# Transformer block with attention, gated convolution branch and gated feed-forward layer

A Trainium2 kernel in Tile, and a series of changes to it. Each change is traced through the code, then its result is given.

The input and the weights are each split into a rounded float32r part and a remainder, and TensorE forms the projections from three products in PSUM. The main loop runs 40 units, eight for each of five column chunks; `feed` prepares weight pieces of 1024 columns ahead of it in eight slots per part. Each unit begins with `step()`, which resumes the generators put into `tasks` by `spawn`, so the rotary embedding, attention scores, gate and spectral convolution are issued between the matmuls. The waits between instructions follow from the tiles' access history, and `keep_order` holds each engine to the order in which the code issues its instructions. After the loop come the attention output, the convolution's normalisation, the output projection and the feed-forward layer, part of which uses seven-product matrix multiplication.

## The inputs

The reference program's inputs, by name, type and shape:

~~~text
x: float32 [1, 256, 1024]
norm1_g: float32 [1, 1024]
w_in: float32 [1, 1024, 2560]
glu_b: float32 [1, 1024]
q_norm_g: float32 [1, 64]
k_norm_g: float32 [1, 64]
dw_w: float32 [1, 31, 512]
dw_b: float32 [1, 512]
conv_ln_g: float32 [1, 512]
conv_ln_b: float32 [1, 512]
w_out: float32 [1, 1024, 1024]
norm2_g: float32 [1, 1024]
w_gate: float32 [1, 1024, 2816]
w_up: float32 [1, 1024, 2816]
w_down: float32 [1, 2816, 1024]
~~~

## The kernel

This version passes the check below. Parts that the changes do not touch are left out, as marked.

~~~python
from contextlib import ExitStack
import numpy as np
import concourse.bass as bass
import concourse.tile as tile
from concourse import mybir
F32 = mybir.dt.float32
F32R = mybir.dt.float32r
I32 = mybir.dt.int32
BF16 = mybir.dt.bfloat16
AF = mybir.ActivationFunctionType
ALU = mybir.AluOpType
AX = mybir.AxisListType
P = 128
D = 1024
T = 256
NT = T // P
KT = D // P
W = 512
H = 8
HD = 64
FF = 2816
NF = FF // P
TAPS = 31
EPS = 1e-6
LAGS = TAPS - 1
NB = 47
BW = 2048
PIECE = 1024
TAIL = 4 * LAGS
WARM = 15
WGT = 8
LEAD = 4
EXP_WAIT = (0, 0, 0, 0, 2, 1, 2, 2)
NORM = (1, 1, 3, 1, 0, 3, 2, 2)
PT_WAIT = (8, 4, 4, 8)
S_STEP = 3
HEAD = (2, 0, 1, 2, 5, 2, 3, 3)
P_BUFS = 7
U_AHEAD = (14, 15, 16, 16, 16, 17, 17, 18, 18, 18, 19, 19, 19, 20, 20, 22)
HF_WAIT = 0
E_WAIT = 1
HL_WAIT = 3
THIRD = 0
UA_WAIT = 1
Y_WAIT = 1
Y_POOL = ()
VS_LATE = 0
LFEED = 0
HS = 0
LN_WAIT = 3
NORM_WAIT = 4
CG_STEP = 8
SQ_STEP = 9
SPECTRA = 21
PW_GAP = 3
K_GAP = 1
Q_GAP = 2
QT_WAIT = 3
KT_WAIT = 4
S_WAIT = 4
GLU0_WAIT = 3
L1 = 6
L2 = 31
X_ROUND = (0, 1, 2)
SS_WAIT = 2
OUT_LATE = 6
PAIRS = "FFFPFFFFFFP"
FAST = [p for p in range(NF // 2) if PAIRS[p] == "F"]
PLAIN = [p for p in range(NF // 2) if PAIRS[p] == "P"]
DOWN = 72
SOONER = 4
BEHIND = {SOONER: 0, 75: 70, 78: 72, 81: 75, 82: 78, 83: 78, 86: 80, 89: 83, 92: 86, 95: 89, 98: 92, 101: 97}
BY_DMA = [*range(45, 64, 3), 74, *(j for j in BEHIND if j > SOONER)]
FAR = 46
SUMS = {66: 0, 69: 1}
FORMS_LATE = 11
def _round12(a):
    i = np.ascontiguousarray(a, np.float32).view(np.uint32).astype(np.uint64)
    i = (i + 0x7FF + ((i >> 12) & 1)) & ~np.uint64(0xFFF)
    return i.astype(np.uint32).view(np.float32)
def _parts(a):
    hi = _round12(a)
    return np.stack([hi, a - hi], 1)
def _turned(a):
    return np.concatenate([a[:P + 1], a[:P:-1]], 0)
def _constants():
    def waves(n, t):
        ang = 2 * np.pi * ((t[:, None] * (2 * np.arange(n // 2) + 1)[None, :]) % (2 * n)) / (2 * n)
        return np.cos(ang), -np.sin(ang)
    row = np.arange(P)
    c, _ = waves(T, row)
# ... lines 92 to 96 left out
    tail = np.concatenate([ir, -ir, ii, ii], 1).T / LAGS * (row < LAGS)
    tail = np.concatenate([tail, (row == 0)[None], np.zeros((P - TAIL - 1, P))], 0)
    inv = _parts(np.concatenate([c.T * 2 / T, s.T * 2 / T, tail], 1).astype(np.float32))
    lag = TAPS - 1 - np.arange(TAPS)
# ... lines 101 to 106 left out
    out = {"fwd": fwd, "inv": inv, "taps": taps}
    at = _turned(np.arange(T))
    tri = [np.where(b[None, :] <= b[:, None], 0.0, -1e30) for b in (at[:P], at[P:])]
    out["mask"] = np.concatenate([tri[0], np.zeros((P, P)), tri[1]], 1).astype(np.float32)
    out["ident"] = np.eye(P, dtype=np.float32)
    return out
def _rotation():
    freq = np.power(np.float32(10000.0), -np.arange(0, HD, 2, dtype=np.float32) / np.float32(HD)).astype(np.float32)
    ang = np.arange(T, dtype=np.float32)[:, None] * freq[None, :]
    cos, sin = np.cos(ang.astype(np.float64)), np.sin(ang.astype(np.float64))
    tab = np.concatenate([cos, cos, -sin, sin], 1).astype(np.float32)
    return _turned(tab).reshape(NT, P, 2 * HD).transpose(1, 0, 2)
def keep_order(nc, tc):
    info = lambda: mybir.DependencyInfo(mybir.DependencyClass.NoSync, mybir.DependencyReason.DATA)
    last = {}
    for ins in list(nc.cur_bb.bb.instructions):
        if not hasattr(ins, "engine") or type(ins).__name__.startswith("BassTile"):
            continue
        if ins.engine in last:
            tc.add_manual_dep(ins, last[ins.engine].name, info(), reason="order")
        last[ins.engine] = ins
def build(nc, tc, t):
    with ExitStack() as ctx:
        _build(nc, tc, t, ctx)
    keep_order(nc, tc)
def _build(nc, tc, t, ctx):
    pool = lambda name, bufs=1, **kw: ctx.enter_context(tc.tile_pool(name=name, bufs=bufs, **kw))
# ... lines 134 to 141 left out
    early = early_ctx.enter_context(tc.tile_pool(name="early", bufs=1))
    turn_of = [0]
    def mm_bank(name, cols=512, at=None):
        if at is None:
            at = turn_of[0]
            turn_of[0] = (at + 1) % 4
        return psum.tile([P, cols], F32, name=name, tag=f"mm{at}")
    def t_bank(name, tag="t"):
        return psum.tile([P, 512], F32, name=name, tag=tag, bufs=2)
    def work(name, tag, bufs, shape=(P, W), dt=F32):
        return early.tile(list(shape), dt, name=name, tag=tag, bufs=bufs)
    def load(pl, name, shape, eng=nc.sync, **kw):
        tl = pl.tile(shape, F32, name="c_" + name, **kw)
        eng.dma_start(tl, t[name])
        return tl
# ... lines 157 to 159 left out
    def spawn(gen, wait=0):
        tasks.append([now[0] + wait, gen])
    def step():
        for task in list(tasks):
            while task in tasks and task[0] <= now[0]:
                try:
                    task[0] = now[0] + next(task[1])
                except StopIteration:
                    tasks.remove(task)
        now[0] += 1
    blocks, pieces = {}, {}
    homes_of = {}
    def load_block(where, between=None):
        i = len(blocks) + 2
        if i > NB or i == NB and where != homes_of[NB - 4]:
            return
        pl, tag = where
        r = pl.tile([P, BW], F32, name=f"raw{i}", tag=tag)
        blocks[i], homes_of[i] = r, where
        if i == NB:
            nc.sync.dma_start(r.rearrange("p (i d) -> p i d", i=NT), ffn["kept"])
            return
        if between:
            between()
        n = PIECE if between else 0
        nc.sync.dma_start(r[:, n:], t["w"][i - 2][:, n:])
    def split(dst, src, eng):
        nc.scalar.activation(dst[0], src, AF.Copy)
        eng.tensor_tensor(dst[1], src, dst[0].bitcast(F32), op=ALU.subtract)
    def new_piece():
        j = turns[len(pieces)]
        z = places.index(min(places))
        places[z] = j
        pieces[j] = [wgt.tile([P, PIECE], F32R, name=f"w{s}{j}", tag=f"w{s}{z}") for s in "hl"]
        i, a = divmod(j * PIECE, BW)
        if j >= DOWN:
            return pieces[j], down_piece(*down[j - DOWN]), j
        return pieces[j], blocks[i][:, a:a + PIECE] if i > 1 and j != SOONER else None, j
    def low_part(dst, src, by_dma=False):
        if by_dma:
            nc.scalar.activation(dst[1], dst[0].bitcast(F32), AF.Copy, scale=-1.0)
            nc.gpsimd.dma_start(dst[1], src.bitcast(F32R), accum_op=ALU.add)
        else:
            nc.vector.tensor_tensor(dst[1], src, dst[0].bitcast(F32), op=ALU.subtract)
# ... lines 204 to 208 left out
    def add_up(q):
        if q not in wsums:
            w = blocks[DOWN // 2 + FAST[q]]
            u = wsums[q] = keep.tile([P, 4 * W], F32, name=f"t{q}", tag="big_" + "hl"[q % 2])
            nc.vector.tensor_tensor(u[:, 0:2 * W], w[:, 0:2 * W], w[:, W:3 * W], op=ALU.add)
            nc.vector.tensor_tensor(u[:, 2 * W:3 * W], u[:, 0:W], w[:, 2 * W:3 * W], op=ALU.add)
            nc.vector.tensor_tensor(u[:, 3 * W:], u[:, 2 * W:3 * W], w[:, 3 * W:], op=ALU.add)
    def down_piece(p, a):
        w = blocks[DOWN // 2 + p]
        if p in PLAIN:
            return w[:, a * PIECE:(a + 1) * PIECE]
        if a == 0:
            return w[:, 2 * W:]
        add_up(FAST.index(p))
        return wsums[FAST.index(p)][:, (2 * a - 2) * W:2 * a * W]
    def home(j):
        i, a = divmod(j * PIECE, BW)
        if j >= DOWN:
            p, a = down[j - DOWN]
            if a and p in FAST:
                return None
            i, a = DOWN // 2 + p, (a if p in PLAIN else 1) * PIECE
        return t["w"][i - 2][:, a:a + PIECE]
    def single(q):
        i = DOWN // 2 + FAST[q]
        if q == len(FAST) - 1:
            nc.scalar.activation(b11[q % 3][0], blocks[i][:, 0:W], AF.Copy)
            low_part(b11[q % 3], t["w"][i - 2][:, 0:W], True)
            return
        split(b11[q % 3], blocks[i][:, 0:W], nc.vector)
        load_block(homes_of[i])
    def feed(upto, more=1):
        last = DOWN + len(down) - 1
        while len(pieces) <= min(upto + more, last):
            dst, src, j = new_piece()
            nc.scalar.activation(dst[0], src, AF.Copy)
            if j in BY_DMA:
                low_part(dst, home(j) or src, True)
            waiting.append((dst, src, j))
            waiting.sort(key=lambda w: w[2])
        while waiting and waiting[0][2] <= upto:
            dst, src, j = waiting.pop(0)
            if j not in BY_DMA:
                low_part(dst, src)
            if j < DOWN and j % 2:
                load_block(homes_of[j // 2])
            elif j >= DOWN and down[j - DOWN][0] in FAST[2:-1] and down[j - DOWN][1] == 0:
                single(FAST.index(down[j - DOWN][0]))
            elif j >= DOWN and down[j - DOWN][0] in PLAIN and down[j - DOWN][1]:
                load_block(homes_of[DOWN // 2 + down[j - DOWN][0]])
    def wtile(col, width):
        j, c = divmod(col, PIECE)
        return [p[:, c:c + width] for p in pieces[j]]
    def mm2(jobs, first, last):
        seen, left = set(), {}
        for z, *_ in jobs:
            left[z] = left.get(z, 0) + 1
        for z, out, w, both in jobs:
            left[z] -= 1
            nc.tensor.matmul(out.rearrange("p (a q) -> p a q", a=2), w[0], both, start=z in first and z not in seen,
                             stop=False)
            nc.tensor.matmul(out[:, 0:T], w[1], both[:, 0, :], start=False, stop=z in last and left[z] == 0)
            seen.add(z)
    def halves(out, bank, side):
        nc.scalar.activation(side, bank[:, T:], AF.Copy)
        nc.vector.tensor_tensor(out, bank[:, 0:T], side, op=ALU.add)
    def mm3(out, lhs, rhs, start, stop):
        nc.tensor.matmul(out, lhs[0], rhs[0], start=start, stop=False)
        nc.tensor.matmul(out, lhs[1], rhs[0], start=False, stop=False)
        nc.tensor.matmul(out, lhs[0], rhs[1], start=False, stop=stop)
    def mm3s(out, pairs):
        ops = [(l[a], r[0]) for l, r in pairs for a in range(2)] + [(l[0], r[1]) for l, r in pairs]
        for a, (l, r) in enumerate(ops):
            nc.tensor.matmul(out, l, r, start=a == 0, stop=a == len(ops) - 1)
    def seed(y, v):
        nc.vector.tensor_scalar(y.bitcast(I32), v.bitcast(I32), -0.5, 0x5F3759DF, op0=ALU.mult, op1=ALU.add)
    def newton(y, v, a):
        for _ in range(3):
            nc.gpsimd.tensor_tensor(a, y, y, op=ALU.mult)
            nc.gpsimd.tensor_tensor(a, a, v, op=ALU.mult)
            nc.gpsimd.tensor_scalar(a, a, -0.5, 1.5, op0=ALU.mult, op1=ALU.add)
            nc.gpsimd.tensor_tensor(y, y, a, op=ALU.mult)
    def rsqrt(pl, v, n, name):
        y = pl.tile([P, n], F32, name=name)
        a = pl.tile([P, n], F32, name=name + "a")
        seed(y, v)
        for _ in range(3):
            nc.vector.scalar_tensor_tensor(a, y, -0.5, y, op0=ALU.mult, op1=ALU.mult)
            nc.vector.tensor_tensor(a, a, v, op=ALU.mult)
            nc.vector.scalar_tensor_tensor(y, a, 1.5, y, op0=ALU.add, op1=ALU.mult)
        return y
    r_bc = keep.tile([P, T], F32, name="r_bc")
    ones = nc.const_aps.tensor(1.0, [P, T], BF16)
    one = nc.const_aps.tensor(1.0, [P, 1], F32)
    table = const.tile([P, 1], F32, name="table")
    nc.scalar.activation(table, one, AF.Sigmoid)
    firsts = [raw.tile([P, BW], F32, name=f"first{j}", tag=f"raw{j}") for j in range(KT // 2)]
    at = 0
    def load_first(to):
        nonlocal at
        n = P * to.shape[1]
        nc.sync.dma_start(to, t["first"][at:at + n].rearrange("(p c) -> p c", p=P))
        at += n
    g1_here = firsts[0][:, 0:KT]
    xT, w0, w1 = [], [], []
    for kt in range(KT):
        r, o = firsts[kt // 2], kt % 2 * (W + T) + (KT if kt < 2 else 0)
        load_first(r[:, o if kt else 0:o + W + T])
        xT.append(r[:, o:o + T])
        w0.append(r[:, o + T:o + T + W])
        if kt < 2:
            w1.append(firsts[1 + kt][:, BW - W:])
            load_first(w1[kt])
    g1 = const.tile([P, KT], F32, name="c_g1")
    nc.gpsimd.tensor_copy(g1, g1_here)
    warm = t_bank("warm")
    for _ in range(WARM):
        nc.tensor.matmul(warm[:, 0:T], ones[:, 0:P], ones, start=True, stop=True)
    xh = keep.tile([P, KT, T], F32R, name="xh", tag="big_h")
    xl = keep.tile([P, KT, T], F32R, name="xl", tag="big_l")
    def split_x(kt):
        g = (g1 if kt else g1_here)[:, kt:kt + 1]
        if kt in X_ROUND:
            nc.vector.tensor_scalar(xh[:, kt, :], xT[kt], g, None, op0=ALU.mult)
        else:
            nc.scalar.activation(xh[:, kt, :], xT[kt], AF.Copy, scale=g)
        yield
        nc.vector.scalar_tensor_tensor(xl[:, kt, :], xT[kt], g, xh[:, kt, :].bitcast(F32),
                                       op0=ALU.mult, op1=ALU.subtract)
        yield
    def split_w(dst, src, parts):
        for a in parts:
            nc.scalar.activation(dst[0][:, a], src[:, a], AF.Copy)
        yield
        for a in parts:
            nc.vector.tensor_tensor(dst[1][:, a], src[:, a], dst[0][:, a].bitcast(F32), op=ALU.subtract)
        yield
    in_two, in_one = (slice(0, T), slice(T, W)), (slice(0, W),)
    xtok = []
    def load_xtok(i):
        xtok.append(early.tile([P, D], F32, name=f"xtok{i}", tag=("hh", "hl")[i]))
        nc.sync.dma_start(xtok[i], t["xtok"][i])
    other = None
    for kt in range(KT):
        if kt % 2 == 0:
            dst, _, _ = new_piece()
            if not kt:
                other, _, _ = new_piece()
        sl = slice(kt % 2 * W, kt % 2 * W + W)
        both = [split_x(kt), split_w([p[:, sl] for p in dst], w0[kt], in_one if kt else in_two)]
        for _ in range(2):
            for s in both:
                next(s)
        if kt < 2:
            for _ in split_w([p[:, sl] for p in other], w1[kt], in_one):
                pass
        if kt == 1:
            turn = early.tile([P, NT + 2, 2 * HD], F32, name="turn")
            load_block((raw, "raw0"), lambda: nc.sync.dma_start(turn, t["turn"]))
            rope, gqk = turn[:, 0:NT], turn[:, NT:]
        elif kt == 3:
            load_block((raw, "raw1"))
            load_xtok(0)
        elif kt == 5:
            load_xtok(1)
            load_block((raw, "raw2"))
    ident = load(const, "ident", [P, P])
    load_block((raw, "raw3"))
    taps = load(early, "taps", [96, 2 * P + TAIL], tag="Y", bufs=3)
    dwr = early.tile([96, W], F32, name="dwr", tag="Y", bufs=3)
    nc.sync.dma_start(dwr, t["dw_w"])
    mask = load(early, "mask", [P, 3 * P])
    G = {}
    spans = ((0, P), (P, P), (2 * P, TAIL))
    spl = (slice(0, P), slice(P, 3 * P))
    v = early.tile([P, NT + 2 * NT * H], F32, name="v")
    c = early.tile([P, NT + 2 * NT * H], F32, name="c")
    ca = early.tile([P, NT + 2 * NT * H], F32, name="ca")
    v1e = early.tile([P, NT], F32, name="v1e")
    nk = NT * H
    early_part, late_part = slice(0, nk + NT), slice(nk + NT, None)
    by_head = lambda a: {1: a[:, 0:nk].rearrange("p (i h) -> p i h", i=NT),
                         0: a[:, late_part].rearrange("p (i h) -> p i h", i=NT)}
    mq, cqk, rstd1 = by_head(v), by_head(c), c[:, nk:nk + NT]
    sums = early.tile([P, NT, 2], F32, name="sums1")
    cg = early.tile([P, 2, NT, 2 * HD], F32, name="cg")
    def tables_task():
        nc.vector.tensor_tensor(cg, rope[:, None].to_broadcast([P, 2, NT, 2 * HD]),
                                gqk[:, :, None, :].to_broadcast([P, 2, NT, 2 * HD]), op=ALU.mult)
        yield SQ_STEP - CG_STEP
        sq = early.tile([P, NT, W], F32, name="sqx", tag="sg")
        for i in range(NT):
            for a in range(2):
                nc.scalar.activation(sq[:, a], xtok[i][:, a * W:(a + 1) * W], AF.Square, accum_out=sums[:, i, a:a + 1])
        x = v[:, nk:nk + NT]
        nc.gpsimd.tensor_tensor(x, sums[:, :, 0], sums[:, :, 1], op=ALU.add)
        nc.gpsimd.tensor_scalar(x, x, 1.0 / D, EPS, op0=ALU.mult, op1=ALU.add)
        nc.gpsimd.tensor_scalar(v1e, x, EPS, None, op0=ALU.mult)
        yield 2
        G["glub"] = load(early, "rows", [P, 3, W])
        G["cols"] = load(const, "cols", [P, 18])
        G["keep"], G["minus"] = G["cols"][:, 16:17], G["cols"][:, 17:18]
    def spectra_task():
        tapr = early.tile([96, 2 * P + TAIL], F32R, name="tapr")
        nc.scalar.activation(tapr, taps, AF.Copy)
        dws = early.tile([96, W], F32R, name="dws")
        nc.scalar.activation(dws, dwr, AF.Copy)
        nc.vector.tensor_tensor(dws[32:64, :], dwr[32:64, :], dws[32:64, :].bitcast(F32), op=ALU.subtract)
        yield PW_GAP
        Ws = G["Ws"] = early.tile([P, 3, W], F32, name="Ws")
        for j, (o, n) in enumerate(spans):
            b = t_bank(f"pw{j}")
            nc.tensor.matmul(b[:n, :], tapr[:, o:o + n], dws, start=True, stop=True)
            nc.scalar.activation(Ws[:n, j, :], b[:n, :], AF.Copy)
            yield 1
        Y = G["Y"] = [work(f"Y{j}", "Y", 3) for j in range(3)]
        nc.sync.dma_start(Y[2][TAIL:TAIL + 1, :], t["dw_b"])
    def rope_half(bank, z, i, name):
        hw = HD // 2
        p3 = heads3(bank)
        t1, t2 = (work(f"{name}t{a}{i}", "tmp", 6) for a in "12")
        t23 = heads3(t2)
        tab = lambda a, b: cg[:, z, i, None, a:b].to_broadcast([P, H, b - a])
        nc.vector.tensor_tensor(heads3(t1), p3, tab(0, HD), op=ALU.mult)
        nc.vector.tensor_tensor(t23[:, :, :hw], p3[:, :, hw:], tab(HD, HD + hw), op=ALU.mult)
        nc.vector.tensor_tensor(t23[:, :, hw:], p3[:, :, :hw], tab(HD + hw, 2 * HD), op=ALU.mult)
        sq = work(f"{name}sq{i}", "sq", 2)
        nc.scalar.activation(sq, bank, AF.Square)
        (nc.gpsimd if z else nc.vector).tensor_tensor(t1, t1, t2, op=ALU.add)
        return t1, lambda: nc.vector.tensor_reduce(mq[z][:, i, :], heads3(sq), axis=AX.X, op=ALU.add)
    def root(part):
        seed(c[:, part], v[:, part])
        newton(c[:, part], v[:, part], ca[:, part])
    def mean_square(z):
        for i in range(NT):
            nc.vector.tensor_scalar(mq[z][:, i, :], mq[z][:, i, :], 1.0 / HD, v1e[:, i:i + 1], op0=ALU.mult, op1=ALU.add)
    def k_task(banks):
        kr, totals = [], []
        for i in range(NT):
            t1, total = rope_half(banks[i], 1, i, "k")
            kr.append(t1)
            totals.append(total)
            yield K_GAP
        G["kr"] = kr
        for total in totals:
            total()
        mean_square(1)
        root(early_part)
    def transposed(rs, dst, name):
        for i in range(NT):
            b = t_bank(f"{name}T{i}").rearrange("p (a q) -> p a q", a=4)
            for a in range(4):
                nc.tensor.transpose(b[:, a, :], rs[i][:, a * P:(a + 1) * P], ident)
            nc.scalar.activation(dst[:, :, i * P:(i + 1) * P], b, AF.Copy)
        yield 1
    def first_norm():
        nc.vector.tensor_reduce(v[:, 0:NT], sums, axis=AX.X, op=ALU.add)
        nc.vector.tensor_scalar(v[:, 0:NT], v[:, 0:NT], 1.0 / D, EPS, op0=ALU.mult, op1=ALU.add)
        G["v1e"] = early.tile([P, NT], F32, name="v1e")
        nc.vector.tensor_scalar(G["v1e"], v[:, 0:NT], EPS, None, op0=ALU.mult)
    def q_task(banks):
        kqT = keep.tile([P, 2, 4, T], F32, name="kqT", tag="x2T")
        G["kT"], G["qT"] = kqT[:, 0], kqT[:, 1]
        qr, totals = [], []
        for i in range(NT):
            t1, total = rope_half(banks[i], 0, i, "q")
            totals.append(total)
            qr.append(t1)
            if i == 0:
                yield Q_GAP
        spawn(transposed(qr, G["qT"], "q"), QT_WAIT)
        yield 1
        for i in range(NT):
            r3 = heads3(G["kr"][i])
            nc.vector.tensor_tensor(r3, r3, cqk[1][:, i, :, None].to_broadcast([P, H, HD]), op=ALU.mult)
        spawn(transposed(G["kr"], G["kT"], "k"), KT_WAIT)
        yield 1
        for total in totals:
            total()
        mean_square(0)
        root(late_part)
        G["scq"] = early.tile([P, NT, H], F32, name="scq")
        nc.gpsimd.tensor_scalar(G["scq"], cqk[0], HD ** -0.5, None, op0=ALU.mult)
        for name, shape in (("fwd", [P, 2, 2 * P + TAIL]), ("inv", [P, 2, 3 * P])):
            tl = early.tile(shape, F32R, name=name)
            nc.gpsimd.dma_start(tl, t[name])
            G[name] = (tl[:, 0], tl[:, 1])
        yield S_WAIT
        G["sums"] = early.tile([P, NT, H], F32, name="sums")
        G["pT"], G["behind"] = [None] * H, []
        spawn(score_task(), S_STEP)
    def score_task():
        wide = [mm_bank(f"S{a}", at=(turn_of[0] + a) % 4) for a in range(2)]
        late = [t_bank(f"S{4 + a}", "t") for a in range(2)]
        half = [t_bank(f"S{2 + a}", "s") for a in range(2)]
        first, second = slice(0, P), slice(P, 3 * P)
        places = []
        for a in range(2):
            for full, o in ((wide[a], 0), (late[a], T)):
                places.append((a + (4 if o else 0), (full[:, first], full[:, second])))
                places.append((a + (6 if o else 2), (full[:, 3 * P:], half[a][:, o:o + T])))
        places = dict(places)
        for j in range(H // 2):
            for i, (q, k) in enumerate(((first, first), (slice(P, T), slice(0, T)))):
                for a in range(2):
                    rows = slice(a * HD, (a + 1) * HD)
                    nc.tensor.matmul(places[2 * j + a][i], G["qT"][rows, j, q], G["kT"][rows, j, k],
                                     start=True, stop=True)
        for h in range(H):
# ... lines 518 to 550 left out
    def turn_p(h, p):
        b = t_bank(f"pT{h}", "s" if h > 5 else "t")
        for a in range(3):
            nc.tensor.transpose(b[:, a * P:(a + 1) * P], p[:, a * P:(a + 1) * P], ident)
        G["pT"][h] = work(f"pTs{h}", f"pTs{h}", 1, shape=(P, 3 * P))
        nc.scalar.activation(G["pT"][h], b[:, 0:3 * P], AF.Copy)
    def gate_task(banks):
        G["sg"] = early.tile([P, NT, W], F32, name="sgt", tag="sg")
        us = []
        for i in range(NT):
            u = work(f"ug{i}", "tmp", 6)
            nc.vector.scalar_tensor_tensor(u, banks[i], rstd1[:, i:i + 1], G["glub"][:, 1, :], op0=ALU.mult, op1=ALU.add)
            us.append(u)
        yield 2
        for i in range(NT):
            nc.scalar.activation(G["sg"][:, i, :], us[i], AF.Sigmoid)
        nc.scalar.activation(table, one, AF.Exp)
    def conv_task(banks):
        hh = early.tile([P, 3, W], F32R, name="hh", tag="hh")
        hl = early.tile([P, 3, W], F32R, name="hl", tag="hl")
        us = []
        for i in range(NT):
            u = work(f"ua{i}", "tmp", 6)
            nc.vector.scalar_tensor_tensor(u, banks[i], rstd1[:, i:i + 1], G["glub"][:, 0, :], op0=ALU.mult, op1=ALU.add)
            nc.vector.tensor_tensor(u, u, G["sg"][:, i, :], op=ALU.mult)
            us.append(u)
# ... lines 577 to 580 left out
        nc.vector.scalar_tensor_tensor(ue, us[1], G["minus"], us[0], op0=ALU.mult, op1=ALU.add)
        if HS == 1:
            nc.scalar.activation(hh[:, 2, :], us[1], AF.Copy)
        nc.scalar.activation(hh[:, 0, :], ue, AF.Copy)
        if HS == 2:
            yield 0
        nc.vector.scalar_tensor_tensor(uo, us[0], G["keep"], us[1], op0=ALU.mult, op1=ALU.add)
        nc.scalar.activation(hh[:, 1, :], uo, AF.Copy)
        if HS != 1:
            nc.scalar.activation(hh[:, 2, :], us[1], AF.Copy)
        yield HL_WAIT
        for j, u in enumerate((ue, uo, us[1])):
            nc.vector.tensor_tensor(hl[:, j, :], u, hh[:, j, :].bitcast(F32), op=ALU.subtract)
        yield HF_WAIT
        fwd = G["fwd"]
        hf = []
        def spectrum(j):
            n, o = spans[j][1], j * P
            b = mm_bank(f"hf{j}")
            mm3(b[:n, :], [f[:, o:o + n] for f in fwd], (hh[:, j, :], hl[:, j, :]), True, True)
            hf.append(b)
        for j in range(2):
            spectrum(j)
        yield Y_WAIT
        Ws, Y = G["Ws"], G["Y"]
        def combine(j):
            pa, pb = (work(f"y{a}{j}", "tmp", 6) for a in "ab")
            nc.vector.tensor_tensor(pa, hf[0], Ws[:, j, :], op=ALU.mult)
            nc.vector.tensor_tensor(pb, hf[1], Ws[:, 1 - j, :], op=ALU.mult)
            eng = nc.gpsimd if j in Y_POOL else nc.vector
            return lambda: eng.tensor_tensor(Y[j], pa, pb, op=(ALU.subtract, ALU.add)[j])
        combine(0)()
        second = combine(1)
        def third():
            second()
            spectrum(2)
            nc.vector.tensor_tensor(Y[2][:TAIL, :], hf[2][:TAIL, :], Ws[:TAIL, 2, :], op=ALU.mult)
        G["third"] = third
        while "vs" not in G:
            yield 1
        yh = early.tile([P, 3, W], F32R, name="yh", tag="hh")
        yl = early.tile([P, 3, W], F32R, name="yl", tag="hl")
        G["ys"] = [(yh[:n, j, :], yl[:n, j, :]) for j, n in enumerate((P, P, TAIL + 1))]
        for j in range(3):
            n = P if j < 2 else TAIL + 1
            split(G["ys"][j], Y[j][:n, :], nc.vector)
    def ln_task():
        inv = G["inv"]
        st = early.tile([P, 6], F32, name="st")
        mv = early.tile([P, 2], F32, name="mv")
        vv = early.tile([P, NT], F32, name="vv")
        sums = {}
        for j in (1, 0, 2):
            b = sums[j] = t_bank(f"cv{j}", "s" if j < 2 else "t")
            n = TAIL + 1 if j == 2 else P
            mm3(b, [m[:n, j * P:(j + 1) * P] for m in inv], G["ys"][j], True, True)
        odd, even, late = (work(f"cv{a}", "tmp", 6) for a in "oel")
        nc.vector.tensor_tensor(odd, sums[1], G["glub"][:, 2, :], op=ALU.add)
        nc.scalar.activation(even, sums[0], AF.Copy)
        nc.vector.scalar_tensor_tensor(late, even, G["minus"], odd, op0=ALU.mult, op1=ALU.add)
        nc.vector.scalar_tensor_tensor(even, odd, G["keep"], even, op0=ALU.mult, op1=ALU.add)
        nc.vector.tensor_tensor(even, sums[2], even, op=ALU.add)
        cv = [even, late]
        total = early.tile([P, 3], F32, name="total")
# ... lines 645 to 649 left out
        nc.vector.bn_aggr(mv, st)
        nc.vector.tensor_scalar(vv[:, 1:2], total[:, 2:3], 1.0 / W, EPS, op0=ALU.mult, op1=ALU.add)
        nc.vector.tensor_scalar(vv[:, 0:1], mv[:, 1:2], EPS, None, op0=ALU.add)
        lr = rsqrt(early, vv, NT, "lr")
        nb = early.tile([P, NT], F32, name="nb")
# ... lines 655 to 663 left out
        cs = early.tile([P, 4, T], F32, name="cs", tag="sg")
        mixh, mixl = G["mix"]
        lng, lnb = G["cols"][:, 8:12], G["cols"][:, 12:16]
        for a2 in range(2):
            b = t_bank(f"cT{a2}").rearrange("p (a q) -> p a q", a=2)
            for a in range(2):
                for i in range(NT):
                    c = 2 * a2 + a
                    nc.tensor.transpose(b[:, a, i * P:(i + 1) * P], yn[i][:, c * P:(c + 1) * P], ident)
            for a in range(2):
                c = 2 * a2 + a
                nc.scalar.activation(cs[:, c, :], b[:, a, :], AF.Silu, scale=lng[:, c:c + 1], bias=lnb[:, c:c + 1])
            sl = slice(4 + 2 * a2, 6 + 2 * a2)
            split((mixh[:, sl, :], mixl[:, sl, :]), cs[:, 2 * a2:2 * a2 + 2, :], nc.vector)
    spawn(tables_task(), CG_STEP)
    spawn(spectra_task(), SPECTRA)
    after = (k_task, q_task, gate_task, conv_task, None)
    units = [(chunk, kt) for kt in range(2) for chunk in range(2)]
    units += [u for u in [(chunk, kt) for chunk in range(5) for kt in range(KT)] if u not in units]
    p_banks = {}
    for unit, (chunk, kt) in enumerate(units):
        step()
        ahead = unit // 2 + 1 if unit < L1 else (unit + 3) // 2 if unit < L2 else unit // 2 + 3
        feed(ahead if unit < 3 * KT else U_AHEAD[unit - 3 * KT])
        if unit == L1 - 1:
            feed(ahead + 1)
        if kt == 0:
            p_banks[chunk] = [mm_bank(f"p{chunk}{i}") for i in range(NT)]
        banks = p_banks[chunk]
        w = wtile((chunk * KT + kt) * W, W)
        sls = [slice(i * P, (i + 1) * P) for i in range(NT)]
        order = [(i, a, z) for a in (0, 2, 1) for z in (in_one if unit else in_two) for i in range(NT)]
        for i, a, z in order:
            nc.tensor.matmul(banks[i][:, z], (xh, xh, xl)[a][:, kt, sls[i]], w[a % 2][:, z],
                             start=kt == a == z.start == 0, stop=kt == KT - 1 and a == 1)
        if kt < KT - 1:
            continue
        if after[chunk]:
            spawn(after[chunk](banks))
    vs = G["vs"] = early.tile([P, NT, W], F32, name="vs", tag="sg")
    nc.scalar.activation(vs[:, 0, :], banks[0], AF.Copy, scale=rstd1[:, 0:1])
    nc.scalar.activation(vs[:, 1, :], banks[1], AF.Copy, scale=rstd1[:, 1:2])
    if THIRD:
        G["third"]()
    for h, p in G["behind"]:
        turn_p(h, p)
    if not THIRD:
        G["third"]()
    mix = G["mix"] = [keep.tile([P, KT, T], F32R, name="mix" + s, tag="big_" + s) for s in "hl"]
    O = [None, None]
    for h in range(H):
        if h % 2 == 0:
            step()
        base, pair = (h % 2) * HD, h // 2
        if h % 4 == 0:
            O[h // 4] = mm_bank(f"O{h // 4}").rearrange("p (a q) -> p a q", a=2)
        o = O[pair // 2][base:base + HD, pair % 2, :]
        hs = slice(h * HD, (h + 1) * HD)
        nc.tensor.matmul(o, vs[:, 0, hs], G["pT"][h][:, 0:T], start=True, stop=False)
        nc.tensor.matmul(o[:, P:], vs[:, 1, hs], G["pT"][h][:, T:], start=False, stop=True)
        if h % 4 == 3:
            sl = slice(pair - 1, pair + 1)
            split([m[:, sl, :] for m in mix], O[h // 4], nc.vector)
    spawn(ln_task())
    x2 = keep.tile([P, NT, D], F32, name="x2", tag="x2T")
    nc.sync.dma_start(x2, t["xtok"].rearrange("i p d -> p i d"))
    ffn = {}
    po = {}
    for n in range(2):
        for i in range(NT):
            po[i, n] = mm_bank(f"po{i}{n}")
    def lead(half, d):
        if half:
            return LEAD if 0 < d < OUT_LATE else LEAD - 1
        return LEAD - 2 + (d >= 2) + (d >= 4)
    def out_product(k, n, w, i):
        for a, (l, r) in enumerate(((0, 0), (0, 1), (1, 0))):
            nc.tensor.matmul(po[i, n], G["mix"][l][:, k, i * P:(i + 1) * P], w[r], start=k == a == 0,
                             stop=k == KT - 1 and a == 2)
    def square(i, n):
        nc.scalar.activation(ffn["sq"], x2[:, i, n * W:(n + 1) * W], AF.Square, accum_out=ffn["ssq"][:, i, n:n + 1])
    def x2_task(i, n):
        cols = x2[:, i, n * W:(n + 1) * W]
        nc.vector.tensor_tensor(cols, po[i, n], cols, op=ALU.add)
        if i == n == 1:
            ffn["kept"] = dram.tile([P, NT, D], F32, name="kept")
# ... lines 750 to 782 left out
    for d in range(8):
# ... lines 784 to 786 left out
        if d == 0:
            early_ctx.close()
            late = ffn["late"] = pool("late")
            xg = late.tile([P, 2, KT, T], F32R, name="g2")
            ffn["h"], ffn["l"] = xg[:, 0], xg[:, 1]
            acts = late.tile([P, 2, 2 * len(PLAIN), T], F32R, name="act")
            forms = [late.tile([P, 2, 7, P], F32R, name=f"forms{q}") for q in range(len(FAST) - 1)]
            b11[0] = [late.tile([P, W], F32R, name="b11" + a) for a in "hl"]
            ffn["sq"] = late.tile([P, W], F32, name="sq", tag="ps")
            ffn["ssq"] = late.tile([P, NT, 2], F32, name="ssq")
# ... lines 797 to 810 left out
    side = lambda name: late.tile([P, T], F32, name=name, tag="side", bufs=2)
    def norm2_task():
        assert ffn["squared"]
        v2 = late.tile([P, NT], F32, name="v2")
# ... lines 815 to 817 left out
        wide = late.tile([P, NT, P], F32, name="wide", tag="side", bufs=2)
        ffn["rs"] = (y, late.tile([P, NT], F32, name="nrs"))
# ... lines 820 to 827 left out
    def glu_task(f, pg, pu):
        tg = late.tile([P, T], F32, name=f"tg{f}", tag="tg", bufs=2)
# ... lines 830 to 835 left out
        if pair in PLAIN:
            ac = late.tile([P, T], F32, name=f"ac{f}", tag="ac")
        else:
            q = FAST.index(pair)
            if q not in pair_sums:
                pair_sums[q] = late.tile([P, 9 * P], F32, name=f"ps{q}", tag="ps")
# ... lines 842 to 905 left out
    other = late.tile([P, 4 * W + 14 * P], F32R, name="other", tag="g2")
# ... lines 907 to 909 left out
    def add(m, lhs, rhs, last=False):
        first = m not in banks
        if first:
            mm = homes.get(m, "mm") == "mm"
            banks[m] = mm_bank(f"sum{m}", rhs.shape[1]) if mm else t_bank(f"sum{m}", homes[m])
        nc.tensor.matmul(banks[m], lhs, rhs, start=first, stop=last)
    def plain(pair, a, to, part=slice(0, W)):
        f = 2 * PLAIN.index(pair) + a
        for n in range(2):
            if len(to) > 1:
                step()
            wn = [p[:, n * W:(n + 1) * W][:, part] for p in pieces[index[pair, a]]]
            for l, r in ((0, 0), (1, 0), (0, 1)):
                for i in range(NT):
                    if 2 * i + n in to:
                        m = to[2 * i + n]
                        add(m, acts[:, l, f, i * P:(i + 1) * P], wn[r],
                            r == a == 1 and pair == PLAIN[-2 if m == C22 else -1])
    of = {M2: (0, 0, 1), N4: (1, 2, 1), M1: (2, None, 0), N5: (3, 1, 0), M6: (4, 2, 0), N3: (5, 0, 0), M7: (6, 1, 1)}
    def seventh(q, m):
        form, part, side = of[m]
        rhs = b11[q % 3]
        if part is not None:
            rhs = [p[:, side * W:(side + 1) * W] for p in pieces[index[FAST[q], part]]]
        for l, r in ((0, 0), (1, 0), (0, 1)):
            add(m, forms[q][:, l, form, :], rhs[r], r == 1 and q == len(FAST) - 1 and homes[m] == "mm")
# ... lines 936 to 956 left out
    onto = lambda x, bank, r: nc.vector.scalar_tensor_tensor(x, bank, r, x, op0=ALU.mult, op1=ALU.add)
    def beside(x, to, of, r):
        nc.scalar.activation(to, of, AF.Copy, scale=r)
        nc.gpsimd.tensor_tensor(x, x, to, op=ALU.add)
# ... lines 961 to 963 left out
    rest = keep.tile([P, 4, W], F32, name="rest", tag="big_" + "hl"[len(FAST) % 2])
# ... lines 965 to 985 left out
def _layout(a):
    A = {k: np.asarray(v) for k, v in a.items()}
# ... lines 988 to 1017 left out
    return {
# ... lines 1019 to 1025 left out
        "dw_w": np.tile(np.concatenate([A["dw_w"][0], np.zeros((1, W), np.float32)], 0), (3, 1)),
        "dw_b": A["dw_b"],
    }
def kernel(**inputs):
# ... lines 1030 to 1034 left out
    t = {k: nc.dram_tensor(k, v.shape, mybir.dt.from_np(v.dtype), kind="ExternalInput").ap() for k, v in arrays.items()}
    t["out"] = nc.dram_tensor("out", (T, D), F32, kind="ExternalOutput").ap()
# ... lines 1037 to 1042 left out
~~~

## The check

Each version is built for the chip and then run in the instruction-level simulator with its race detector on. The run must end, and the outputs must be finite and agree with the reference within bounds. A version can fail by a data race (a PSUM bank conflict among them), a semaphore race, a deadlock, NaN or inf, wrong values, a read of memory that it has not written, or a refusal by the build. The simulator fills memory that was never written with NaN and refuses most reads of bytes that still belong to an earlier tile. Tile gives a tile its slot at its first write; tiles of one tag take their slots in the order in which the code first writes them, while other ready work may be reordered; a deadlock over slots is found when the kernel is built.

## Change 1, to the kernel above

~~~diff
--- before.py
+++ after.py
@@ -28,6 +28,7 @@
 PIECE = 1024
 TAIL = 4 * LAGS
 WARM = 15
+XT = 1
 WGT = 8
 LEAD = 4
 EXP_WAIT = (0, 0, 0, 0, 2, 1, 2, 2)
@@ -42,18 +43,18 @@
 HL_WAIT = 3
 THIRD = 0
 UA_WAIT = 1
-Y_WAIT = 1
+Y_WAIT = 2
 Y_POOL = ()
 VS_LATE = 0
 LFEED = 0
-HS = 0
+HS = 2
 LN_WAIT = 3
 NORM_WAIT = 4
-CG_STEP = 8
-SQ_STEP = 9
+CG_STEP = 9
+SQ_STEP = 12
 SPECTRA = 21
 PW_GAP = 3
-K_GAP = 1
+K_GAP = 2
 Q_GAP = 2
 QT_WAIT = 3
 KT_WAIT = 4
@@ -368,12 +369,25 @@
             rope, gqk = turn[:, 0:NT], turn[:, NT:]
         elif kt == 3:
             load_block((raw, "raw1"))
-            load_xtok(0)
+            if XT == 0:
+                load_xtok(0)
         elif kt == 5:
-            load_xtok(1)
+            if XT == 0:
+                load_xtok(1)
             load_block((raw, "raw2"))
+            if XT in (1, 2):
+                load_xtok(0)
+            if XT == 1:
+                load_xtok(1)
+    if XT == 3:
+        load_xtok(0)
+        load_xtok(1)
     ident = load(const, "ident", [P, P])
     load_block((raw, "raw3"))
+    if XT in (4, 5):
+        load_xtok(0)
+    if XT in (2, 4, 5):
+        load_xtok(1)
     taps = load(early, "taps", [96, 2 * P + TAIL], tag="Y", bufs=3)
     dwr = early.tile([96, W], F32, name="dwr", tag="Y", bufs=3)
     nc.sync.dma_start(dwr, t["dw_w"])
~~~

The change issues both `load_xtok` DMAs after the `raw2` block load, and retunes `Y_WAIT`, `HS`, `CG_STEP`, `SQ_STEP` and `K_GAP`. Two things are to be checked: whether `conv_task` sets `G["third"]` before the code after the unit loop calls it, and whether `tables_task` writes `cg` and `v1e` ahead of every read of them in `k_task`.

The loop runs 40 units with one `step()` each; count the steps from 0. Chunk 3 ends with unit 31, so `conv_task` starts in step 32. Its printed waits are `yield 0` under `HS == 2`, which resumes within the same step, then `HL_WAIT` 3, `HF_WAIT` 0 and `Y_WAIT` 2. They sum to 5 and put `G["third"] = third` in step 37. The last step is 39, so two steps are in hand for the four unprinted lines, which the diff leaves alone. The call after the loop finds its entry unless those lines wait longer than two steps; `UA_WAIT`, named like the `ua` tiles and printed without a use, is 1.

`tables_task` writes `cg` in step 9 and, `SQ_STEP - CG_STEP` = 3 later, `v1e` and its columns of `v` in step 12. Chunk 0 ends with unit 9. `k_task` therefore reads `cg` in steps 10 and 12, and after two gaps of `K_GAP` = 2 it calls `mean_square(1)` and `root(early_part)` in step 14. Every read follows its write.

The moved loads queue behind the `raw2` block, which waits only for splits already issued; `xtok` is first read in step 12.

Verdict: it passes the check.

Result: the version passed the check.

## Change 2, on top of change 1

This one passes the check and is taken as given; a later change starts from it.

~~~diff
--- before.py
+++ after.py
@@ -31,11 +31,11 @@
 XT = 1
 WGT = 8
 LEAD = 4
-EXP_WAIT = (0, 0, 0, 0, 2, 1, 2, 2)
-NORM = (1, 1, 3, 1, 0, 3, 2, 2)
+EXP_WAIT = (0, 0, 0, 0, 2, 1, 2, 0)
+NORM = (1, 1, 3, 1, 0, 3, 1, 2)
 PT_WAIT = (8, 4, 4, 8)
 S_STEP = 3
-HEAD = (2, 0, 1, 2, 5, 2, 3, 3)
+HEAD = (2, 0, 0, 2, 5, 2, 3, 5)
 P_BUFS = 7
 U_AHEAD = (14, 15, 16, 16, 16, 17, 17, 18, 18, 18, 19, 19, 19, 20, 20, 22)
 HF_WAIT = 0
@@ -60,8 +60,8 @@
 KT_WAIT = 4
 S_WAIT = 4
 GLU0_WAIT = 3
-L1 = 6
-L2 = 31
+L1 = 11
+L2 = 34
 X_ROUND = (0, 1, 2)
 SS_WAIT = 2
 OUT_LATE = 6
@@ -305,10 +305,10 @@
     nc.scalar.activation(table, one, AF.Sigmoid)
     firsts = [raw.tile([P, BW], F32, name=f"first{j}", tag=f"raw{j}") for j in range(KT // 2)]
     at = 0
-    def load_first(to):
+    def load_first(to, eng=nc.sync):
         nonlocal at
         n = P * to.shape[1]
-        nc.sync.dma_start(to, t["first"][at:at + n].rearrange("(p c) -> p c", p=P))
+        eng.dma_start(to, t["first"][at:at + n].rearrange("(p c) -> p c", p=P))
         at += n
     g1_here = firsts[0][:, 0:KT]
     xT, w0, w1 = [], [], []
@@ -319,7 +319,7 @@
         w0.append(r[:, o + T:o + T + W])
         if kt < 2:
             w1.append(firsts[1 + kt][:, BW - W:])
-            load_first(w1[kt])
+            load_first(w1[kt], nc.scalar)
     g1 = const.tile([P, KT], F32, name="c_g1")
     nc.gpsimd.tensor_copy(g1, g1_here)
     warm = t_bank("warm")
@@ -418,6 +418,7 @@
         nc.gpsimd.tensor_tensor(x, sums[:, :, 0], sums[:, :, 1], op=ALU.add)
         nc.gpsimd.tensor_scalar(x, x, 1.0 / D, EPS, op0=ALU.mult, op1=ALU.add)
         nc.gpsimd.tensor_scalar(v1e, x, EPS, None, op0=ALU.mult)
+        G["v1e"] = v1e
         yield 2
         G["glub"] = load(early, "rows", [P, 3, W])
         G["cols"] = load(const, "cols", [P, 18])
@@ -448,7 +449,7 @@
         nc.vector.tensor_tensor(t23[:, :, hw:], p3[:, :, :hw], tab(HD + hw, 2 * HD), op=ALU.mult)
         sq = work(f"{name}sq{i}", "sq", 2)
         nc.scalar.activation(sq, bank, AF.Square)
-        (nc.gpsimd if z else nc.vector).tensor_tensor(t1, t1, t2, op=ALU.add)
+        nc.vector.tensor_tensor(t1, t1, t2, op=ALU.add)
         return t1, lambda: nc.vector.tensor_reduce(mq[z][:, i, :], heads3(sq), axis=AX.X, op=ALU.add)
     def root(part):
         seed(c[:, part], v[:, part])
@@ -475,11 +476,6 @@
                 nc.tensor.transpose(b[:, a, :], rs[i][:, a * P:(a + 1) * P], ident)
             nc.scalar.activation(dst[:, :, i * P:(i + 1) * P], b, AF.Copy)
         yield 1
-    def first_norm():
-        nc.vector.tensor_reduce(v[:, 0:NT], sums, axis=AX.X, op=ALU.add)
-        nc.vector.tensor_scalar(v[:, 0:NT], v[:, 0:NT], 1.0 / D, EPS, op0=ALU.mult, op1=ALU.add)
-        G["v1e"] = early.tile([P, NT], F32, name="v1e")
-        nc.vector.tensor_scalar(G["v1e"], v[:, 0:NT], EPS, None, op0=ALU.mult)
     def q_task(banks):
         kqT = keep.tile([P, 2, 4, T], F32, name="kqT", tag="x2T")
         G["kT"], G["qT"] = kqT[:, 0], kqT[:, 1]
~~~

## Change 3, on top of change 1

~~~diff
--- before.py
+++ after.py
@@ -43,18 +43,18 @@
 HL_WAIT = 3
 THIRD = 0
 UA_WAIT = 1
-Y_WAIT = 2
+Y_WAIT = 1
 Y_POOL = ()
 VS_LATE = 0
 LFEED = 0
-HS = 2
+HS = 0
 LN_WAIT = 3
 NORM_WAIT = 4
-CG_STEP = 9
-SQ_STEP = 12
+CG_STEP = 8
+SQ_STEP = 15
 SPECTRA = 21
 PW_GAP = 3
-K_GAP = 2
+K_GAP = 1
 Q_GAP = 2
 QT_WAIT = 3
 KT_WAIT = 4
~~~

The change sets `SQ_STEP` to 15 and returns `Y_WAIT`, `HS`, `CG_STEP` and `K_GAP` to 1, 0, 8 and 1. Two things are to be checked: whether `tables_task` writes `v1e` and its columns of `v` before `mean_square(1)` and `root(early_part)` read them, and whether `sqx` is finished with its `sg` slot before `gate_task` writes `sgt`.

Count the unit loop's steps from 0. Chunk 0 ends with unit 9, so `k_task` runs in step 10. With `K_GAP` = 1 its two `rope_half` calls fall in steps 10 and 11, and `mean_square(1)` and `root(early_part)` in step 12. `tables_task` writes `cg` in step 8 and then yields `SQ_STEP - CG_STEP` = 7. Its second part, with the only write of `v1e`, is issued in step 15.

The `tensor_scalar` in `mean_square(1)` thus names `v1e[:, i:i + 1]` three steps before any instruction fills it. Dependencies follow the issue order, so the later write is held behind the read, never the reverse. `root(early_part)` also reads `v[:, nk:nk + NT]` unwritten, but its `seed` comes after `mean_square(1)` on the same in-order engine, so `v1e` is met first.

`sqx` takes the single `sg` slot in step 15. `gate_task` starts in step 24 and writes `sgt` in step 26, so that place holds. The K normalisation still reads memory that nothing has written.

Verdict: it reads memory that it has not written, or goes out of bounds.

Result: the version read memory that it had not written, or went out of bounds.

~~~text
RuntimeError: Attempt to read data for sbuf tensor v1e_185 (id: 39) accessed memory that's uninitialized
~~~

## Change 4, to the kernel above

~~~diff
--- before.py
+++ after.py
@@ -607,8 +607,7 @@
             pa, pb = (work(f"y{a}{j}", "tmp", 6) for a in "ab")
             nc.vector.tensor_tensor(pa, hf[0], Ws[:, j, :], op=ALU.mult)
             nc.vector.tensor_tensor(pb, hf[1], Ws[:, 1 - j, :], op=ALU.mult)
-            eng = nc.gpsimd if j in Y_POOL else nc.vector
-            return lambda: eng.tensor_tensor(Y[j], pa, pb, op=(ALU.subtract, ALU.add)[j])
+            return lambda: nc.vector.tensor_tensor(Y[j], pa, pb, op=(ALU.subtract, ALU.add)[j])
         combine(0)()
         second = combine(1)
         def third():
@@ -678,26 +677,22 @@
     spawn(tables_task(), CG_STEP)
     spawn(spectra_task(), SPECTRA)
     after = (k_task, q_task, gate_task, conv_task, None)
-    units = [(chunk, kt) for kt in range(2) for chunk in range(2)]
-    units += [u for u in [(chunk, kt) for chunk in range(5) for kt in range(KT)] if u not in units]
-    p_banks = {}
-    for unit, (chunk, kt) in enumerate(units):
-        step()
-        ahead = unit // 2 + 1 if unit < L1 else (unit + 3) // 2 if unit < L2 else unit // 2 + 3
-        feed(ahead if unit < 3 * KT else U_AHEAD[unit - 3 * KT])
-        if unit == L1 - 1:
-            feed(ahead + 1)
-        if kt == 0:
-            p_banks[chunk] = [mm_bank(f"p{chunk}{i}") for i in range(NT)]
-        banks = p_banks[chunk]
-        w = wtile((chunk * KT + kt) * W, W)
-        sls = [slice(i * P, (i + 1) * P) for i in range(NT)]
-        order = [(i, a, z) for a in (0, 2, 1) for z in (in_one if unit else in_two) for i in range(NT)]
-        for i, a, z in order:
-            nc.tensor.matmul(banks[i][:, z], (xh, xh, xl)[a][:, kt, sls[i]], w[a % 2][:, z],
-                             start=kt == a == z.start == 0, stop=kt == KT - 1 and a == 1)
-        if kt < KT - 1:
-            continue
+    unit = 0
+    for chunk in range(5):
+        banks = [mm_bank(f"p{chunk}{i}") for i in range(NT)]
+        for kt in range(KT):
+            step()
+            ahead = unit // 2 + 1 if unit < L1 else (unit + 3) // 2 if unit < L2 else unit // 2 + 3
+            feed(ahead if unit < 3 * KT else U_AHEAD[unit - 3 * KT])
+            if unit == L1 - 1:
+                feed(ahead + 1, LFEED)
+            w = wtile(unit * W, W)
+            unit += 1
+            sls = [slice(i * P, (i + 1) * P) for i in range(NT)]
+            order = [(i, a) for a in (0, 2, 1) for i in range(NT)]
+            for i, a in order:
+                nc.tensor.matmul(banks[i], (xh, xh, xl)[a][:, kt, sls[i]], w[a % 2], start=kt == 0 and a == 0,
+                                 stop=kt == KT - 1 and a == 1)
         if after[chunk]:
             spawn(after[chunk](banks))
     vs = G["vs"] = early.tile([P, NT, W], F32, name="vs", tag="sg")
~~~

The change runs the projection units chunk by chunk with full-width matmuls, passes `LFEED` to one `feed` call, and fixes `combine` to `nc.vector`. Two things are to be checked: whether `pieces` holds the right columns, in a slot not yet reused, at each `wtile(unit * W, W)`, and whether `cg` and `v1e` are written before `k_task`, now spawned after eight units, reads them.

Unit `u` takes piece `u // 2` at column `(u % 2) * 512`. `new_piece` has no block for pieces 0 to 3 and `SOONER` = 4; these five are filled before the loop from `w0` and `w1`. At unit 5, `feed(ahead + 1, LFEED)` tests `5 <= 4` and makes nothing. Unit 6 makes piece 5 and unit 7 writes its low part, ahead of unit 10. From unit 6 to unit 23 `ahead` is `(u + 3) // 2`, and from 24 `U_AHEAD` stays at least one above `u // 2`.

With eight slots, a piece displaces the one eight below it. Up to unit 23 that one was last read ten or more units earlier; from 24 the closest case is unit 26, where piece 17 displaces piece 9, last read at unit 19. Each bank gets one `start`, at `kt == 0 and a == 0`.

Chunk 0 ends with unit 7, so `k_task` and `tables_task` are both due in step 8. `spawn` appended `tables_task` first and `step()` walks `tasks` in order, so `cg` is written first. `v1e` is written in step 9 and read in step 10.

Verdict: it passes the check.

Result: the version passed the check.

## Change 5, on top of change 2

~~~diff
--- before.py
+++ after.py
@@ -449,14 +449,14 @@
         nc.vector.tensor_tensor(t23[:, :, hw:], p3[:, :, :hw], tab(HD + hw, 2 * HD), op=ALU.mult)
         sq = work(f"{name}sq{i}", "sq", 2)
         nc.scalar.activation(sq, bank, AF.Square)
-        nc.vector.tensor_tensor(t1, t1, t2, op=ALU.add)
+        (nc.gpsimd if z else nc.vector).tensor_tensor(t1, t1, t2, op=ALU.add)
         return t1, lambda: nc.vector.tensor_reduce(mq[z][:, i, :], heads3(sq), axis=AX.X, op=ALU.add)
     def root(part):
         seed(c[:, part], v[:, part])
         newton(c[:, part], v[:, part], ca[:, part])
     def mean_square(z):
         for i in range(NT):
-            nc.vector.tensor_scalar(mq[z][:, i, :], mq[z][:, i, :], 1.0 / HD, v1e[:, i:i + 1], op0=ALU.mult, op1=ALU.add)
+            nc.vector.tensor_scalar(mq[z][:, i, :], mq[z][:, i, :], 1.0 / HD, G["v1e"][:, i:i + 1], op0=ALU.mult, op1=ALU.add)
     def k_task(banks):
         kr, totals = [], []
         for i in range(NT):
~~~

The change returns the K addition in `rope_half` to `nc.gpsimd` and makes `mean_square` read the `v1e` tile through `G["v1e"]`. Two things are to be checked: whether the sum that `nc.gpsimd` writes to `t1` is complete before `q_task` multiplies it in place, and whether `tables_task` has assigned `G["v1e"]` before the first `mean_square` call looks it up.

The addition on `nc.gpsimd` reads `t1` and `t2`, both SBUF tiles from `work`; the Trainium skill's PSUM page bars GPSIMD from PSUM, where neither lies. With `K_GAP` = 2 the two additions are issued in steps 10 and 12, counting the unit loop's steps from 0. `q_task` starts in step 16, yields `Q_GAP` = 2 and then 1, and multiplies the same tiles on `nc.vector` in step 19. The access history makes that multiplication wait for the addition, which by the skill's GPSIMD page completes only when all eight cores have written.

Tag `tmp` has six slots. K uses four and Q's first pair two; Q's second pair, in step 18, can take those of K's `t2` tiles, whose last readers are the additions already issued. No circle forms.

`tables_task` runs its second part in step 12 and there assigns `G["v1e"] = v1e`. `mean_square(1)` looks it up in step 14 and `mean_square(0)` in step 20. The entry is the tile itself, so the reads keep their dependency on its write.

Verdict: it passes the check.

Result: the version passed the check.
